# A change to a kernel

A Trainium2 kernel in Tile for eight cores. Each change is traced through the code before it is run; then its result is given, and at the end why.

## The inputs

From the reference program:

~~~python
D_MODEL = 2048
BATCH = 1
SEQ = 1024
DEPTH = 1
HEAD_DIM = 64
N_HEADS_DIL = 12
DIL_PATTERNS = ((128, 1), (512, 4), (2048, 16))
DIL_BLOCK = 128
N_HEADS_GLA = 4
GLA_DK = 128
GLA_DV = 256
GLA_GATE_RANK = 16
GLA_TAU = 16.0
GLA_CHUNK = 64
N_HEADS_MEM = 4
MEM_LEN = 256
REL_BUCKETS = 32
REL_MAX_DIST = 2048
EPS = 1e-6
NEG_INF = -1e30
D_DIL = N_HEADS_DIL * HEAD_DIM
D_GLA_K = N_HEADS_GLA * GLA_DK
D_GLA_V = N_HEADS_GLA * GLA_DV
D_MEM = N_HEADS_MEM * HEAD_DIM
D_MIX = D_DIL + D_GLA_V + D_MEM
IN_SIZES = (D_DIL, D_DIL, D_DIL,
            D_GLA_K, D_GLA_K, D_GLA_V,
            GLA_GATE_RANK,
            D_MEM,
            D_MIX)
D_IN_PROJ = sum(IN_SIZES)
IN_SPLIT_IDX = tuple(int(i) for i in np.cumsum(IN_SIZES)[:-1])
kernel_name = "hybrid_dilated_gla_memory_block"
_drawn_inputs = setup_float32
def setup_float32(seed: int = 0) -> dict:
    key = jax.random.key(0)
    ks = jax.random.split(key, 12)
    nrm = lambda k, shape, s: jax.random.normal(k, shape, jnp.float32) * s
    return {
        "x": nrm(ks[0], (BATCH, SEQ, D_MODEL), 1.0),
        "mem": nrm(ks[1], (BATCH, MEM_LEN, D_MODEL), 1.0),
        "norm_pre_w": 1.0 + nrm(ks[2], (DEPTH, D_MODEL), 0.02),
        "w_in": nrm(ks[3], (DEPTH, D_MODEL, D_IN_PROJ), D_MODEL ** -0.5),
        "rel_bias": nrm(ks[4], (REL_BUCKETS, N_HEADS_DIL), 0.1),
        "w_gla_gate2": nrm(ks[5], (DEPTH, GLA_GATE_RANK, D_GLA_K), GLA_GATE_RANK ** -0.5),
        "b_gla_gate": nrm(ks[6], (DEPTH, D_GLA_K), 0.1),
        "gla_norm_w": 1.0 + nrm(ks[7], (DEPTH, GLA_DV), 0.02),
        "mem_norm_w": 1.0 + nrm(ks[8], (DEPTH, D_MODEL), 0.02),
        "w_mem_kv": nrm(ks[9], (DEPTH, D_MODEL, 2 * D_MEM), D_MODEL ** -0.5),
        "w_out": nrm(ks[10], (DEPTH, D_MIX, D_MODEL), D_MIX ** -0.5),
        "norm_post_w": 1.0 + nrm(ks[11], (DEPTH, D_MODEL), 0.02),
    }
def setup_float32(seed=0):
    import zlib
    import numpy as np
    out = dict(_drawn_inputs(seed))
    spreads = {}
    factors = {'rel_bias': 6.885, 'gla_norm_w': 4.005, 'mem_norm_w': 8.0, 'norm_post_w': 4.111}
    for name, (base, spread) in spreads.items():
        noise = np.random.default_rng([zlib.crc32(name.encode()), seed]).standard_normal(out[name].shape)
        drawn = base * np.exp(spread * noise) if base else spread * noise
        out[name] = __import__('jax').numpy.asarray(drawn.astype(out[name].dtype))
    for name, factor in factors.items():
        out[name] = (out[name] * factor).astype(out[name].dtype)
    return out
def setup_inputs():
    return {k: jnp.asarray(v).astype(jnp.bfloat16) for k, v in setup_float32(0).items()}
~~~

## The kernel

This version passes the check below. Parts that the changes do not touch are left out, as marked.

~~~python
import itertools
import math
import ml_dtypes
import numpy as np
from concourse import bass, mybir
from concourse.libnrt import (
    TRN2_NUM_CORES_PER_NODE,
    PhysicalAddress,
    get_dma_mask_from_physical,
    logical_to_physical_core_id,
)
from concourse.kernels.custom_comms.operand import DstId, remote_transfer
BF16 = mybir.dt.bfloat16
F32 = mybir.dt.float32
AF = mybir.ActivationFunctionType
ALU = mybir.AluOpType
AX = mybir.AxisListType
POOL = mybir.EngineType.Pool
EPS = 1e-6
NEG = -1e30
NH = 3
def input_shard_spec():
    grp = ("core_a", "core_b")
    return {
        "x": (None, "hbm", None),
        "mem": (None, "hbm", None),
        "rel_bias": (None, grp),
        "w_gla_gate2": (None, None, grp),
        "b_gla_gate": (None, grp),
    }
def bucket(dist):
    n = np.maximum(dist, 1).astype(np.float32)
    large = 16 + (
        np.log(n / np.float32(16)) / np.float32(math.log(2048 / 16)) * np.float32(16)
    ).astype(np.int32)
    large = np.minimum(large, 31)
    return np.where(dist < 16, dist, large)
# ... lines 38 to 55 left out
def phys_of(node):
    return [
        logical_to_physical_core_id(lg, node, trn_type="TRN2")
        for lg in range(TRN2_NUM_CORES_PER_NODE)
    ]
def transfer(arm, rank, mask, sem, src, dst):
    lg = arm.logical - arm.logical % 8 + rank
    base = arm.pa.phys - arm.pa.phys % TRN2_NUM_CORES_PER_NODE
# ... lines 64 to 72 left out
        src=src,
        dst=dst,
    )
def legal_mask(arm, rank):
    lg = arm.logical - arm.logical % 8 + rank
    phys = logical_to_physical_core_id(lg % TRN2_NUM_CORES_PER_NODE, arm.node_id_4 & 1, trn_type="TRN2")
    return get_dma_mask_from_physical(arm.pa.phys % TRN2_NUM_CORES_PER_NODE, phys)
def spread(arm, ranks):
    masks, taken = {}, 0
    for k in sorted(ranks, key=lambda k: bin(legal_mask(arm, k)).count("1")):
        free = legal_mask(arm, k) & ~taken
        per = 8 if bin(legal_mask(arm, k)).count("1") == 16 else 4
        mine = [e for e in range(16) if free >> e & 1][:per]
        assert len(mine) == per
        masks[k] = sum(1 << e for e in mine)
        taken |= masks[k]
    return masks
class Plan:
    def __init__(self, banks):
        self.steps, self.banks, self.ahead = {}, banks, 0.0
    def add(self, name, eng, cost, fn, needs=(), bank=None, frees=None, idle=False):
        assert name not in self.steps
        for n in needs:
            assert n in self.steps, (name, n)
        self.steps[name] = dict(name=name, eng=eng, cost=cost, fn=fn, needs=list(needs), bank=bank, frees=frees, idle=idle, ahead=self.ahead)
# ... lines 98 to 137 left out
def kernel(tc, ins, outs):
    nc = tc.nc
    out = outs[0]
    V, S, T, G = nc.vector, nc.scalar, nc.tensor, nc.gpsimd
# ... lines 142 to 165 left out
    ):
        def acc(name, shape=(128, 512), dt=F32):
            return accp.tile(list(shape), dt, name=name, tag="acc")
        turn = itertools.count()
        def tmp(shape, dt, name, bank=None):
            return tmpp.tile(shape, dt, name=name, tag=f"tmp{next(turn) % 5 if bank is None else bank}")
        vpre = sb.tile([16, 128], BF16, name="vpre", tag="th", bufs=2)
# ... lines 173 to 175 left out
        ident = sb.tile([128, 128], BF16, name="ident")
        vecs = sb.tile([35, 128], BF16, name="vecs")
# ... lines 178 to 182 left out
        rb = sb.tile([32, 3], BF16, name="rb")
        gd(out=rb[:], in_=ins["rel_bias"][:, :])
        tab = sb.tile([35, 768], BF16, name="tab", tag="rden0")
        gd(out=tab[:], in_=tab_d[:, :])
        W = w_in[0].rearrange("(k q) c -> q k c", q=128)
        WM = w_mem[0].rearrange("(k q) c -> q k c", q=128)
        Wk = sb.tile([128, 16, 320], BF16, name="Wk", tag="A0")
        Wq = sb.tile([128, 16, 320], BF16, name="Wq", tag="A1")
        Wv = sb.tile([128, 16, 512], BF16, name="Wv", tag="w16")
        Wqk = sb.tile([128, 16, 256], BF16, name="Wqk", tag="Wqk")
        Wg = sb.tile([128, 16, 576], BF16, name="Wg")
        Wm = sb.tile([128, 16, 128], BF16, name="Wm", tag="row", bufs=5)
        xr = [sb.tile([128, 2048], BF16, name=f"xr{t}", tag="row", bufs=5) for t in range(4)]
        def load_v(k0):
            ks = slice(k0, k0 + 8)
            d(out=Wv[:, ks, 0:256], in_=W[:, ks, ds(3328 + 256 * p, 256)])
            d(out=Wv[:, ks, 256:512], in_=W[:, ks, ds(1536 + 192 * p, 256)])
        def load_x(t):
            w = 1024 if t == 0 else 2048
            for c0 in range(0, 2048, w):
                d(out=xr[t][:, c0 : c0 + w], in_=x[0, 128 * t : 128 * t + 128, c0 : c0 + w])
# ... lines 204 to 214 left out
        eps = sb.tile([128, 1], F32, name="eps")
        V.memset(eps[:], EPS)
        onesm = sb.tile([128, 512], BF16, name="onesm")
        G.memset(onesm[:], 1.0)
        reset = sb.tile([128, 512], BF16, name="reset")
        G.memset(reset[:], 1.0)
        G.memset(reset[:, 0:512:64], 0.0)
        vrow = sb.tile([128, 4, 384], BF16, name="vrow")
        vph = sb.tile([128, 4, 384], BF16, name="vph")
        G.memset(vrow[:], 1.0)
        G.memset(vph[:], 1.0)
        mvx = sb.tile([128, 2, 128], BF16, name="mvx")
        G.memset(mvx[:], 1.0)
        nvec = sb.tile([128, 35], F32, name="nvec")
        nwb = sb.tile([128, 16], BF16, name="nwb")
        mwb = sb.tile([128, 16], BF16, name="mwb")
        npre = sb.tile([128, 16], F32, name="npre")
        bg = nvec[:, 34:35]
        def columns():
            vp = tmp([128, 35], BF16, "vp")
            T.transpose(vp[:], vecs[:], ident[0:35, 0:35])
            V.tensor_copy(out=nvec[:], in_=vp[:])
            V.tensor_copy(out=mwb[:], in_=nvec[:, 16:32])
        def pre_columns():
            vp = tmp([128, 16], BF16, "vpp")
            T.transpose(vp[:], vpre[:], ident[0:16, 0:16])
            V.tensor_copy(out=npre[:], in_=vp[:])
            V.tensor_copy(out=nwb[:], in_=vp[:])
        rbx = sb.tile([35, 3, 32], BF16, name="rbx")
        G.memset(rbx[:], 1.0)
        bsrc = sb.tile([96, 2, 384], F32, name="bsrc", tag="st")
        bias1 = sb.tile([128, 3, 256], F32, name="bias1")
        bias23 = sb.tile([128, 3, 256], F32, name="bias23")
        def bias_tiles():
# ... lines 249 to 257 left out
            bd = nc.dram_tensor("bias_scratch", [96, pitch], F32, kind="Internal")
# ... lines 259 to 264 left out
        cst = sb.tile([128, 640], BF16, name="cst")
# ... lines 266 to 268 left out
        rt = sb.tile([128, 2], F32, name="rt")
        d(out=rt[:], in_=rt_d[ds(pid, 1), :, :].rearrange("o q c -> (o q) c"))
        g2w = sb.tile([16, 128], BF16, name="g2w")
        gd(out=g2w[:], in_=ins["w_gla_gate2"][0])
        mr = sb.tile([128, 2048], BF16, name="mr", tag="row", bufs=5)
# ... lines 274 to 278 left out
        def stats_tiles(tag):
            ss = sb.tile([128, 4], F32, name=f"ss_{tag}")
            ja = sb.tile([128, 1024], BF16, name=f"ja_{tag}", tag="PT", bufs=2)
            jv = sb.tile([128, 1024], BF16, name=f"jv_{tag}", tag="PT", bufs=2)
            rstds[tag] = sb.tile([128, 2], F32, name=f"rstd_{tag}")
            return ss, ja, jv, rstds[tag]
        def square_v(jv, row, ss, c, lo, hi):
            V.tensor_tensor_reduce(
                out=jv[:, 0 : hi - lo], in0=row[:, lo:hi], in1=row[:, lo:hi], scale=1.0, scalar=0.0,
                op0=ALU.mult, op1=ALU.add, accum_out=ss[:, c : c + 1],
            )
        def square_s(ja, row, ss, c, lo, hi):
            S.activation(out=ja[:, 0 : hi - lo], in_=row[:, lo:hi], func=AF.Square, accum_out=ss[:, c : c + 1])
        def rsqrt(rstd, ss):
            S.activation(out=rstd[:, 1:2], in_=ss[:, 0:1], func=AF.Ln, scale=1.0 / 2048, bias=rstd[:, 0:1])
            S.activation(out=rstd[:, 1:2], in_=rstd[:, 1:2], func=AF.Exp, scale=-0.5)
        def rest_of(rstd, ss):
            V.tensor_scalar(out=rstd[:, 0:1], in0=ss[:, 1:2], scalar1=1.0 / 2048, scalar2=EPS, op0=ALU.mult, op1=ALU.add)
        def stats(row, tag):
            ss, ja, jv, rstd = stats_tiles(tag)
            square_s(ja, row, ss, 0, 0, 1024)
            square_v(jv, row, ss, 1, 1024, 2048)
            rest_of(rstd, ss)
            rsqrt(rstd, ss)
        def stats_first(row, tag):
            ss, ja, jv, rstd = stats_tiles(tag)
            for h0 in (0, 1024):
                square_s(ja[:, h0 // 2 : h0 // 2 + 512], row, ss, h0 // 512, h0, h0 + 512)
                square_v(jv[:, h0 // 2 : h0 // 2 + 512], row, ss, h0 // 512 + 1, h0 + 512, h0 + 1024)
            V.tensor_reduce(out=ss[:, 0:1], in_=ss[:], axis=AX.X, op=ALU.add)
            S.activation(out=rstd[:, 1:2], in_=ss[:, 0:1], func=AF.Ln, scale=1.0 / 2048, bias=eps[:])
            S.activation(out=rstd[:, 1:2], in_=rstd[:, 1:2], func=AF.Exp, scale=-0.5)
        def scale(row, tag):
            rstd = rstds[tag]
            for c0 in (0, 1024):
                V.tensor_scalar(
                    out=row[:, c0 : c0 + 1024], in0=row[:, c0 : c0 + 1024], scalar1=rstd[:, 1:2], scalar2=None, op0=ALU.mult
                )
        xT = sb.tile([128, 16, 512], BF16, name="xT")
# ... lines 318 to 331 left out
        def xrest(t):
            for i in range(8):
                S.activation(
                    out=xT[:, 8 + i, 128 * t : 128 * t + 128], in_=xps[t][:, i, :], func=AF.Copy, scale=npre[:, 8 + i : 9 + i]
                )
        gv = sb.tile([128, 4, 256], BF16, name="gv")
        kglr = sb.tile([128, 512], BF16, name="kglr")
        k12 = sb.tile([128, 512], BF16, name="k12")
        qz = [sb.tile([128, 512], BF16, name=f"qz{h}") for h in range(4)]
        qb = [sb.tile([128, 512], BF16, name=f"qb{h}") for h in range(3)]
        HP = (slice(64, 128), slice(0, 64), slice(64, 128), slice(0, 64))
        NHP = (slice(0, 64), slice(64, 128), slice(0, 64), slice(64, 128))
# ... lines 344 to 347 left out
        krz = sb.tile([128, 2, 4, 128], BF16, name="krz")
        G.memset(krz[64:128, 0], 0.0)
        G.memset(krz[0:64, 1], 0.0)
        rk12 = sb.tile([128, 512], BF16, name="rk12")
        rk0 = sb.tile([128, 512], BF16, name="rk0")
        rvph = sb.tile([128, 4, 384], BF16, name="rvph")
        rvl = sb.tile([128, 384], BF16, name="rvl")
        rst = sb.tile([128, 256], BF16, name="rst")
        mkvs, rmkv = (sb.tile([128, 128], BF16, name=n) for n in ("mkvs", "rmkv"))
        def mm(o, l, r, k):
            T.matmul(o, l, r, start=(k == 0), stop=(k == 15))
        def full(W_, c0, name):
            ps = acc(name)
            for k in range(16):
                mm(ps[:], W_[:, k, c0 : c0 + 128], xT[:, k, :], k)
            return ps
        jobs, due = [], []
        def job(W_, c0, name, done):
            ps = []
            def step(k):
                if k == 0:
                    ps.append(acc(name))
                mm(ps[0][:], W_[:, k, c0 : c0 + 128], xT[:, k, :], k)
                if k == 15:
                    done(ps[0])
            jobs.extend((step, k) for k in range(16))
        def later(n, fn):
            due.append([n, fn])
        def tick():
            for e in due:
                e[0] -= 1
            for e in [e for e in due if e[0] <= 0]:
                due.remove(e)
                e[1]()
        def fill(n):
            for _ in range(n):
                if jobs:
                    step, k = jobs.pop(0)
                    step(k)
                tick()
        def ph(ap, c):
            return ap[:, c:512:4]
        mg = sb.tile([128, 2, 512], BF16, name="mg")
        md = sb.tile([128, 2, 512], BF16, name="md")
        on = [sb.tile([128, 512], BF16, name=f"on{i}") for i in range(2)]
        vbs = {}
        def vpart(t, k0, k1, c0=0, c1=448):
            if t not in vbs:
                vbs[t] = acc(f"v{t}")
            for k in range(k0, k1):
                T.matmul(
                    vbs[t][:, c0:c1], xT[:, k, 128 * t : 128 * t + 128], Wv[:, k, c0:c1],
                    start=(k == 0 and c0 == 0), stop=(k == 15 and c1 == 448), skip_group_check=True,
                )
        def vout(t):
            vb = vbs[t]
            V.tensor_copy(out=vrow[:, t, 64:192], in_=vb[:, 256:384])
            V.tensor_copy(out=vrow[:, t, 320:384], in_=vb[:, 384:448])
            last = S.copy(out=gv[:, t, :], in_=vb[:, 0:256])
            d(out=vph[32 * t : 32 * t + 32, :, 64:192], in_=vrow[:, t, 64:192])
            d(out=vph[32 * t : 32 * t + 32, :, 320:384], in_=vrow[:, t, 320:384])
            return last
        states = sb.tile([128, 8, 256], BF16, name="states")
# ... lines 411 to 417 left out
        def pair_send(sem, items):
            for arm in tc.SwitchCoreId([POOL], n=128):
                mate = (arm.logical % 8) ^ 1
                cc.remote_dma_fused([transfer(arm, mate, m, cc.sems[sem], a, b) for m, a, b in items])
            cc.wait_inc(cc.sems[sem], 16, acquire=[b for _, _, b in items])
        ENG = {mybir.EngineType.PE, mybir.EngineType.DVE, mybir.EngineType.Activation, mybir.EngineType.Pool}
        order = tc.manual_schedule(engines=ENG)
        order.__enter__()
        warm = sb.tile([128, 512], BF16, name="warm", tag="th", bufs=2)
        V.memset(warm[:], 0.5)
        wp = tmp([128, 512], F32, "wp")
        def warm_up(n):
            for _ in range(n):
                T.matmul(wp[:], warm[:, 0:128], warm[:], start=True, stop=True)
# ... lines 432 to 472 left out
        wo = sb.tile([128, 16, 512], BF16, name="wo", tag="w16")
        memT = sb.tile([128, 16, 128], BF16, name="memT", tag="row", bufs=5)
        def gf(name):
            return sb.tile([128, 512], F32, name=name, tag="gf", bufs=4)
        def keys0(ps):
            S.copy(out=kglr[:], in_=ps[:])
        def keys12(ps):
            nonlocal key_copy
            key_copy = V.tensor_copy(out=k12[:], in_=ps[:])
            pair_send(0, [(0x00FF, k12[:], rk12[:]), (0xFF00, kglr[:], rk0[:])])
        key_copy = None
        kt, qt, qf = (sb.tile([128, 512], BF16, name=n) for n in ("kt", "qt", "qf"))
# ... lines 485 to 491 left out
        def held(after=None, **kw):
            ld = d(**kw)
            tc.add_manual_dep(
                ld.ins, (after or key_copy).ins.name,
                mybir.DependencyInfo(mybir.DependencyClass.Sync, mybir.DependencyReason.DATA),
                reason="keys first",
            )
# ... lines 499 to 503 left out
        def mem_rows(g):
            pt = tmp([128, 8, 128], BF16, f"mtp{g}")
            for i in range(8):
                k = 8 * g + i
                T.transpose(pt[:, i, :], mr[:, 128 * k : 128 * k + 128], ident[:])
            V.tensor_tensor(
                out=memT[:, 8 * g : 8 * g + 8, :], in0=pt[:], in1=mwb[:, 8 * g : 8 * g + 8].unsqueeze(2).to_broadcast([128, 8, 128]), op=ALU.mult
            )
# ... lines 512 to 516 left out
        S.activation(out=az[:], in_=zp[:], func=AF.Abs, bias=bg)
        V.tensor_scalar(out=la[:], in0=zp[:], scalar1=bg, scalar2=0.0, op0=ALU.add, op1=ALU.min)
        fill(3)
        S.activation(out=az[:], in_=az[:], func=AF.Exp, scale=-1.0)
        S.activation(out=az[:], in_=az[:], func=AF.Ln, bias=1.0)
# ... lines 522 to 531 left out
        wpost = sb.tile([128, 512], BF16, name="wpost")
        held(out=wpost[:], in_=ins["norm_post_w"][0:1, ds(512 * p, 512)].to_broadcast([128, 512]))
        V.tensor_tensor_scan(out=cf[:], data0=onesm[:], data1=la[:], initial=0.0, op0=ALU.mult, op1=ALU.add)
        eb, enb, ef = (sb.tile([128, 512], BF16, name=n) for n in ("eb", "enb", "ef"))
        dec = sb.tile([128, 8], F32, name="dec")
        S.activation(out=enb[:], in_=cb[:], func=AF.Exp, scale=-1.0 / 16)
        S.activation(out=eb[:], in_=cb[:], func=AF.Exp, scale=1.0 / 16)
        S.activation(out=dec[:], in_=cb[:, 63:512:64], func=AF.Exp, scale=1.0 / 16)
        S.activation(out=ef[:], in_=cf[:], func=AF.Exp, scale=1.0 / 16)
        bias1m = sb.tile([128, 3, 256], F32, name="bias1m")
# ... lines 542 to 553 left out
        xres = sb.tile([128, 4, 512], BF16, name="xres", tag="row", bufs=5)
# ... lines 555 to 558 left out
        def bank_tile(name, shape, dt, fn):
            def go_(bank):
                t_[name] = tmp(shape, dt, name, bank)
                fn(t_[name])
            return go_
        fills, evacs = [], []
        def project(name, W_, c0, evac, cols=None, shared=False):
            w = cols or slice(0, 512)
            n = w.stop - w.start
            for k in range(0, 16, 512 // n):
                def step(k=k):
                    if k == 0 and not shared:
                        t_[name] = acc(name, (128, n))
                    for i in range(k, k + 512 // n):
                        mm(t_[name][:], W_[:, i, c0 : c0 + 128], xT[:, i, w], i)
# ... lines 574 to 580 left out
        def q_evac(h, bank, prev):
            add(f"qz{h}", "ACT", 0.48, lambda: S.activation(out=qz[h][HP[h], :], in_=t_[bank][HP[h], :], func=AF.Copy, scale=0.125), prev)
            if h < 3:
                add(f"qb{h}", "DVE", 0.35, lambda: V.tensor_copy(
                    out=qb[h][HP[h], :].rearrange("q (b c j) -> q b j c", b=4, c=4),
                    in_=qz[h][HP[h], :].rearrange("q (b j c) -> q b j c", b=4, c=4),
                ), [f"qz{h}"])
        def ev_t2(last):
            q_evac(0, "t2", [last])
            q_evac(3, "t2", [last])
            evacs.append(["qz0", "qz3"])
        def ev_gq(last):
            add("qt", "DVE", 0.6, lambda: V.scalar_tensor_tensor(out=qt[:], in0=t_["gq"][:], scalar=dks, in1=eb[:], op0=ALU.mult, op1=ALU.mult), [last])
            add("qf", "DVE", 0.6, lambda: V.scalar_tensor_tensor(out=qf[:], in0=t_["gq"][:], scalar=dks, in1=ef[:], op0=ALU.mult, op1=ALU.mult), [last])
            evacs.append(["qt", "qf"])
        def ev_t0(last):
            q_evac(1, "t0", [last])
            q_evac(2, "t0", [last])
            evacs.append(["qz1", "qz2"])
        def ev_gk(last):
            add("kt", "DVE", 0.6, lambda: V.tensor_tensor(out=kt[:], in0=t_["gk"][:], in1=enb[:], op=ALU.mult), [last])
            evacs.append(["kt"])
        for q in range(4):
            def mkv_(q=q):
                for k in range(4 * q, 4 * q + 4):
                    mm(t_["mkv"][:], Wm[:, k, :], memT[:, k, :], k)
# ... lines 607 to 613 left out
        def mvp_(t):
            T.transpose(t[:, 0, :], mkvs[64:128, :], ident[64:128, 64:128])
            T.transpose(t[:, 1, :], rmkv[64:128, :], ident[64:128, 64:128])
# ... lines 617 to 620 left out
        def kr_(t):
            for i in range(4):
                T.transpose(t[:, 128 * i : 128 * i + 128], kt[:, 128 * i : 128 * i + 128], ident[:])
# ... lines 624 to 627 left out
        for n in range(8):
            t, hf = divmod(n, 2)
            if hf == 0:
                def up_(u, t=t):
                    for i in range(2):
                        T.matmul(u[:, i, :], krz[:, i, t, :], gv[:, t, :], start=True, stop=True, skip_group_check=True)
                add(f"u{t}", "PE", 0.27, bank_tile(f"u{t}", [128, 2, 256], F32, up_), ["kz0", "kz1"], bank=f"u{t}")
            def tn_(n=n, t=t, hf=hf):
                tn = tns[n] = sb.tile([128, 256], F32, name=f"tn{n}", tag=f"tn{n % 3}")
                u = t_[f"u{t}"][:, hf, :]
                if n == 0:
                    V.tensor_copy(out=tn[:], in_=u)
                else:
                    V.scalar_tensor_tensor(out=tn[:], in0=tns[n - 1][:], scalar=dec[:, n - 1 : n], in1=u, op0=ALU.mult, op1=ALU.add)
            add(f"tn{n}", "DVE", 0.4, tn_, [f"u{t}"] + ([f"tn{n - 1}"] if n else []) + ([f"st{n - 3}"] if n > 2 else []), frees=f"u{t}" if hf else None)
            add(f"st{n}", "ACT", 0.4, lambda n=n: S.activation(out=states[:, n, :], in_=tns[n][:], func=AF.Copy, scale=dec[:, n : n + 1]), [f"tn{n}"])
        def send_states():
            pair_send(2, [(0xFFFF, states[:, 7, :], rst[:])])
            e1.__exit__(None, None, None)
        add("sends", "POOL", 0.3, send_states, ["st7", "sendm"])
        rr = sb.tile([128, 2, 3, 2, 512], BF16, name="rr", tag="st")
        rd, rg = rr[:, 0], rr[:, 1]
        ssr = sb.tile([128, 2, 4, 2], F32, name="ssr")
        e2 = sent = None
        def enter():
            nonlocal e2, cc, sent
            e2 = tc.collective(replica_groups=[list(range(8))], shared_outs=[rr[:], ssr[:, 0, 1:4], x21[:], x31[:]], sems=11, alternate_barrier_sems=True)
            cc = e2.__enter__()
            sent = cc.sems[8]
        def near(arm, rank):
            lm = legal_mask(arm, rank)
            me = arm.logical % 8
            return [e for e in range(16) if lm >> e & 1][(8 * (me // 2 % 2) if bin(lm).count("1") == 16 else 0):][:8]
        def put(sem, pairs, acquire, count, senders=range(8), last=False, wait=True, split=(8,)):
            for arm in tc.SwitchCoreId([POOL], n=512):
                me = arm.logical % 8
                pp_, r = divmod(me, 2)
                if me == 0:
                    if wait:
                        cc.wait_inc(cc.sems[sem], count, acquire=acquire)
                    continue
                if me not in senders:
                    continue
                taken = near(arm, 0)
                masks = [sum(1 << e for e in taken[sum(split[:k]) : sum(split[: k + 1])]) for k in range(len(pairs))]
                cc.remote_dma_fused([
                    transfer(arm, 0, m, cc.sems[sem], src, dst(pp_, r)) for m, (src, dst) in zip(masks, pairs)
                ], local_sem=sent)
                cc.wait_inc(sent, sum(split), acquire_for_writing=[src for src, _ in pairs], block_collective=last)
        fin3 = [sb.tile([128, 4, 512], BF16, name=f"fin3{r}", tag="row", bufs=5) for r in range(2)]
        x21, x31 = (sb.tile([128, 4, 512], BF16, name=f"x{t}1", tag="row", bufs=5) for t in (2, 3))
        sm2, sm3 = (sb.tile([128, 2, 4, 3], F32, name=f"sm{t}") for t in (2, 3))
# ... lines 680 to 682 left out
        for i, z in enumerate((*fin3, sm3, sm2), 2):
            add(f"zero{i}", "POOL", 1.9, lambda z=z: G.memset(z[:], 0.0), ["enter"])
        add("sendx", "POOL", 0.6, lambda: put(
            10, [(xres[:, 2, :], lambda q, r: x21[:, q, :]), (xres[:, 3, :], lambda q, r: x31[:, q, :])],
            [x21[:], x31[:]], 32, senders=(1, 3, 5, 7), split=(4, 4),
        ), ["enter"])
        add("rst", "WIRE", 2.3, lambda: None, ["sends"])
        rstm = sb.tile([128, 256], BF16, name="rstm")
        add("rstm", "DVE", 0.2, lambda: V.tensor_scalar(out=rstm[:], in0=rst[:], scalar1=rt[:, 0:1], scalar2=None, op0=ALU.mult), ["rst"])
        def quad_send(sem, src, dst, acquire):
            for arm in tc.SwitchCoreId([POOL], n=512):
                me = arm.logical % 8
                peers = {j: 2 * ((me // 2) ^ j) + me % 2 for j in (1, 2, 3)}
                masks = spread(arm, peers.values())
                cc.remote_dma_fused([
                    transfer(arm, k, masks[k], cc.sems[sem], src, dst(j)) for j, k in peers.items()
                ], local_sem=sent)
                cc.wait_inc(sent, sum(bin(m).count("1") for m in masks.values()), acquire_for_writing=[src])
            cc.wait_inc(cc.sems[sem], 16, acquire=acquire)
        project("t2", Wq, 0, ev_t2)
        project("gq", Wqk, 128, ev_gq)
        project("t0", Wq, 128, ev_t0)
        def finish(name, bank, olo, mi, val, slot, before=()):
            ov, dv = slice(olo, olo + 64), slice(64 - olo, 128 - olo)
            def ln():
                t_["rd" + name] = sb.tile([128, 512], F32, name=f"rd_{name}", tag="rden" + slot)
                S.activation(out=t_["rd" + name][ov, :], in_=t_[bank][dv, :], func=AF.Ln)
            rd_ = lambda: t_["rd" + name][ov, :]
            add("rl" + name, "ACT", 0.48, ln, [val, *before])
            add("re" + name, "ACT", 0.52, lambda: S.activation(out=rd_(), in_=rd_(), func=AF.Exp, scale=-1.0), ["rl" + name])
            add("on" + name, "DVE", 0.6, lambda: V.tensor_tensor(out=on[mi][ov, :], in0=t_[bank][ov, :], in1=rd_(), op=ALU.mult), ["re" + name], frees=bank)
        def head(h):
            kh, rkh = (kglr, rk0) if h == 0 else (k12, rk12)
            L = M = Mn = J = P = PT = None
            reds = []
            for pi, pair in enumerate(((1, 2), (3, 0), (4, 5), (6, 7))):
# ... lines 719 to 735 left out
                for i, u in enumerate(pair):
                    def red(i=i, u=u, bank=bank):
                        nonlocal L, M
                        if L is None:
                            L = sb.tile([128, 8, 256], F32, name=f"L{h}", tag=f"A{h % 2}")
                            M = sb.tile([128, 8], F32, name=f"M{h}", tag="M", bufs=3)
                        bt = bias23[:, h, :] if u > 3 else (bias1m if u == 0 else bias1)[:, h, :]
                        V.tensor_tensor_reduce(
                            out=L[:, u, :], in0=t_[bank][:, i, :], in1=bt, scale=1.0, scalar=-3e38,
                            op0=ALU.add, op1=ALU.max, accum_out=M[:, u : u + 1],
                        )
                    before = [f"P{h - 2}{k}" for k in range(8)] if h > 1 else []
                    add(f"r{h}{u}", "DVE", 0.345, red, [bank] + before, frees=bank if i else None)
                    reds.append(f"r{h}{u}")
            def maxima():
                nonlocal Mn
                Mn = sb.tile([128, 8], BF16, name=f"Mn{h}", tag="Mn", bufs=3)
                V.tensor_scalar(out=Mn[:], in0=M[:], scalar1=-1.0, scalar2=None, op0=ALU.mult)
            def exchange(mp):
                for b in range(4):
                    T.matmul(mp[:, b, :], selt[:, b, :], Mn[:], start=True, stop=True, skip_group_check=True)
            def joint():
                nonlocal J
                J = sb.tile([128, 8], F32, name=f"J{h}", tag="J", bufs=3)
                mp = t_[f"mp{h}"]
                for c in range(4):
                    cs = slice(32 * c, 32 * c + 32)
                    V.tensor_tensor(out=J[cs, 0:4], in0=Mn[cs, 0:4], in1=mp[cs, :, 4 + c], op=ALU.min)
                    V.tensor_tensor(out=J[cs, 4:8], in0=Mn[cs, 4:8], in1=mp[cs, :, c], op=ALU.min)
# ... lines 765 to 767 left out
            for u in range(8):
                def expo(u=u):
                    nonlocal P
                    if P is None:
                        P = sb.tile([128, 8, 256], BF16, name=f"P{h}", tag=f"P{h % 2}")
                    S.activation(out=P[:, u, :], in_=L[:, u, :], func=AF.Exp, bias=J[:, u : u + 1])
                add(f"P{h}{u}", "ACT", 0.4, expo, [f"J{h}"] + ([f"w{h - 2}{g}" for g in range(2)] if h > 1 else []))
            for g in range(2):
                def turned(pp, g=g):
                    for i in range(4):
                        for s_ in range(2):
                            T.transpose(pp[:, i, s_, :], P[:, 4 * g + i, 128 * s_ : 128 * s_ + 128], ident[:])
                def keep(g=g):
                    nonlocal PT
                    if PT is None:
                        PT = sb.tile([128, 8, 2, 128], BF16, name=f"PT{h}", tag=f"PTh{h % 2}")
                    V.tensor_copy(out=PT[:, 4 * g : 4 * g + 4], in_=t_[f"w{h}{g}"][:])
                add(f"w{h}{g}", "PE", 0.53, bank_tile(f"w{h}{g}", [128, 4, 2, 128], BF16, turned), [f"P{h}{4 * g + i}" for i in range(4)], bank=f"w{h}{g}")
                add(f"pt{h}{g}", "DVE", 0.6, keep, [f"w{h}{g}"] + ([f"val{h - 2}"] if h > 1 else []), frees=f"w{h}{g}")
            def values(ob):
                hv = slice(128 * h, 128 * h + 128)
                for u in (1, 2, 3, 0, 4, 5, 6, 7):
# ... lines 790 to 796 left out
                    for s_ in range(2):
                        T.matmul(
                            od, vs[s_], PT[:, u, s_, :],
                            start=(u == 1 and s_ == 0), stop=(u == 7 and s_ == 1),
                            skip_group_check=True,
                        )
# ... lines 803 to 807 left out
        Pm = sb.tile([128, 4, 256], BF16, name="Pm", tag="PT", bufs=2)
        PTm = sb.tile([128, 4, 2, 128], BF16, name="PTm", tag="PT", bufs=2)
        for g in range(2):
            def mlog(lp, g=g):
                for i in range(2):
                    t = 2 * g + i
                    for c, keys in enumerate((mkvs, rmkv)):
                        T.matmul(
                            lp[:, i, 128 * c : 128 * c + 128], qz[3][:, 128 * t : 128 * t + 128], keys[:],
                            start=True, stop=True, skip_group_check=True,
                        )
            def mmax(g=g):
                t_[f"nm{g}"] = sb.tile([128, 2], F32, name=f"nm{g}", tag="nm", bufs=4)
                V.tensor_reduce(out=t_[f"nm{g}"][:], in_=t_[f"lm{g}"][:], axis=AX.X, op=ALU.max, negate=True)
# ... lines 822 to 827 left out
        def mturn(pp):
            for t in range(4):
                for s_ in range(2):
                    T.transpose(pp[:, t, s_, :], Pm[:, t, 128 * s_ : 128 * s_ + 128], ident[:])
        def mval(ob):
            for s_ in range(2):
                T.matmul(ob[:].rearrange("q (a b) -> q a b", b=128), mvx[:, s_, :], PTm[:, :, s_, :], start=(s_ == 0), stop=(s_ == 1))
# ... lines 835 to 838 left out
        def scores(ap_):
            for t in range(4):
                sl = slice(128 * t, 128 * t + 128)
                T.matmul(ap_[:, sl], kt[:, sl], qt[:, sl], start=True, stop=True, skip_group_check=True)
        at = sb.tile([128, 512], BF16, name="at")
# ... lines 844 to 848 left out
        def square_tile(i):
            sq[i] = sb.tile([128, 512], BF16, name=f"sq{i}", tag="th", bufs=2)
            return sq[i][:]
        gn = [sb.tile([128, 512], BF16, name=f"gn{i}", tag=("eb", "enb")[i]) for i in range(2)]
        for i in range(2):
            def outs_(g_, i=i):
                dv = slice(128 * i, 128 * i + 128)
                for t in range(4):
                    sl = slice(128 * t, 128 * t + 128)
                    T.matmul(g_[:, sl], gv[:, t, dv], at[:, sl], start=(t == 0), stop=False, skip_group_check=True)
                for n in range(1, 8):
                    sl = slice(64 * n, 64 * n + 64)
                    T.matmul(g_[:, sl], states[:, n - 1, dv], qt[:, sl], start=False, stop=False, skip_group_check=True)
                T.matmul(g_[:], rstm[:, dv], qf[:], start=False, stop=True, skip_group_check=True)
            add(f"go{i}", "PE", 0.77, bank_tile(f"go{i}", [128, 512], F32, outs_), ["at", "rstm", "qf", "st6"], bank=f"go{i}")
        def rounded():
            t_["gob"] = sb.tile([128, 512], BF16, name="gob", tag="PT", bufs=2)
            V.tensor_copy(out=t_["gob"][:], in_=t_["go0"][:])
        add("gob", "DVE", 0.6, rounded, ["go0", "ppm"])
        add("sq0", "DVE", 0.33, lambda: V.tensor_tensor(out=square_tile(0), in0=t_["gob"][:], in1=t_["gob"][:], op=ALU.mult), ["gob"])
        add("sq1", "ACT", 0.48, lambda: S.activation(out=square_tile(1), in_=t_["go1"][:], func=AF.Square), ["go1"])
        def sums(ssp):
            T.matmul(ssp[:], onesm[:, 0:128], sq[0][:], start=True, stop=True)
        add("sqs", "DVE", 0.33, lambda: V.tensor_tensor(out=sq[0][:], in0=sq[0][:], in1=sq[1][:], op=ALU.add), ["sq0", "sq1"])
        add("ssp", "PE", 0.27, bank_tile("ssp", [128, 512], F32, sums), ["sqs"], bank="ssp")
        grs = gf("grs")
        add("gr0", "ACT", 0.57, lambda: S.activation(out=grs[:], in_=t_["ssp"][:], func=AF.Ln, scale=1.0 / 256, bias=eps[:]), ["ssp"], frees="ssp")
# ... lines 876 to 884 left out
        def gate_tile(i, kind):
            if "gx" not in t_:
                t_["gx"] = sb.tile([128, 2, 4, 512], BF16, name="gx", tag="Wqk")
            return t_["gx"][:, kind, i, :]
        th_ = [gf("th23"), gf("th01")]
        N_ = 0.06 + 256 / 950
        A_ = 0.06 + 256 / 1100
        def gate(i, hf, cols, other, ready, dst, land, sem):
            name = f"gp{i}{hf}"
            src = dst[:, cols]
            g = lambda: gate_tile(i, 0)[:, cols]
            b = lambda: gate_tile(i, 1)[:, cols]
            e = th_[i < 2][:, 256 * (i % 2) : 256 * (i % 2) + cols.stop - cols.start]
            def ev(last):
                if hf == 0:
                    add(f"g{name}", "DVE", N_, lambda: V.tensor_scalar(out=g(), in0=t_[name][:], scalar1=-60.0, scalar2=None, op0=ALU.max), [last])
                    add(f"e{name}", "ACT", A_, lambda: S.activation(out=e, in_=g(), func=AF.Exp, scale=-1.0), [f"g{name}"])
                    add(f"l{name}", "ACT", A_, lambda: S.activation(out=e, in_=e, func=AF.Ln, bias=1.0), [f"e{name}"])
                    add(f"b{name}", "ACT", A_, lambda: S.activation(out=b(), in_=e, func=AF.Exp, scale=-1.0), [f"l{name}"])
                    add(f"o{name}", "DVE", 0.2, lambda: V.tensor_tensor(out=g(), in0=g(), in1=other[:, cols], op=ALU.mult), [f"e{name}"] + ready)
                    add(f"m{name}", "DVE", 0.2, lambda: V.tensor_tensor(out=src, in0=b(), in1=g(), op=ALU.mult), [f"b{name}", f"o{name}"])
                    evacs.append([f"g{name}"])
                else:
                    add(f"b{name}", "ACT", A_, lambda: S.activation(out=b(), in_=t_[name][:], func=AF.Tanh, scale=0.5), [last, "tanh"])
                    add(f"g{name}", "DVE", N_, lambda: V.scalar_tensor_tensor(out=g(), in0=t_[name][:], scalar=0.5, in1=other[:, cols], op0=ALU.mult, op1=ALU.mult), [last, f"b{name}"] + ready, frees=name if i > 1 else None)
                    add(f"m{name}", "DVE", N_, lambda: V.scalar_tensor_tensor(out=src, in0=b(), scalar=1.0, in1=g(), op0=ALU.add, op1=ALU.mult), [f"b{name}", f"g{name}"])
                    if i < 2:
                        evacs.append([f"g{name}", f"b{name}"])
                add(f"send{name}", "POOL", 0.3, lambda: quad_send(sem, src, lambda j: land[:, j - 1, cols], [land[:, :, cols]]), [f"m{name}", "enter"])
                add(f"wire{name}", "WIRE", 4.0 if hf == 0 else 2.0, lambda: None, [f"send{name}"])
            return ev
        for hf in range(2):
            rows = slice(256 * hf, 256 * hf + 256)
            if hf == 1:
                add("tanh", "ACT", 1.3, lambda: S.preload_act_table_set("exp_and_others"), [f"bgp{i}0" for i in range(4)] + ["rem", "reh0", "reh1", "reh2"])
            for i, c0 in ((2, 320), (3, 448), (1, 0), (0, 128)):
                if hf == 1 and i < 2:
                    rows = slice(256, 384)
                other, ready, dst, land = {
# ... lines 924 to 927 left out
                }[i]
                project(f"gp{i}{hf}", Wg, c0, gate(i, hf, rows, other, ready, dst, land, 4 * hf + i), rows, shared=hf == 1 and i > 1)
        plan.run({"DVE": 1.5, "ACT": 2.0})
        S.preload_act_table_set("natural_log_exp_and_others")
        fin2 = [sb.tile([128, 4, 512], BF16, name=f"fin2{r}", tag=f"P{r}") for r in range(2)]
        for z in fin2:
            V.memset(z[:], 0.0)
        x20 = sb.tile([128, 4, 512], BF16, name="x20", tag="PTh0")
        yr = sb.tile([128, 4], F32, name="yr")
        yw = {}
        def yk(y, t, j, i, first=False, last=False, cols=slice(0, 512)):
            src = (md if i < 2 else mg)[:, i % 2, :] if j == 0 else (rd if i < 2 else rg)[:, j - 1, i % 2, :]
            T.matmul(y[:], src[:, 128 * t : 128 * t + 128], wo[:, 4 * j + i, cols], start=first, stop=last)
        snd2, snd3 = (sb.tile([128, 512], BF16, name=f"snd{t}", tag=("eb", "enb")[t - 2]) for t in (2, 3))
        def norm_steps(t):
            tr = sb.tile([128, 1], F32, name=f"tr{t}", tag="nm", bufs=4)
            V.tensor_reduce(out=tr[:], in_=ssr[:, t].rearrange("q a b -> q (a b)"), axis=AX.X, op=ALU.add)
            S.activation(out=yr[:, t : t + 1], in_=tr[:], func=AF.Ln, scale=1.0 / 2048, bias=eps[:])
            yield
            S.activation(out=yr[:, t : t + 1], in_=yr[:, t : t + 1], func=AF.Exp, scale=-0.5)
            V.scalar_tensor_tensor(
                out=xres[:, t, :], in0=yw[t][:], scalar=yr[:, t : t + 1], in1=xres[:, t, :], op0=ALU.mult, op1=ALU.add
            )
            yield
        def send_rows(t, sem, rows=slice(0, 128)):
            put(
                sem, [(xres[rows, t, :], lambda q, r: fin[r][t][rows, 512 * q : 512 * q + 512])],
                [fin[0][t][rows, 512:2048], fin[1][t][rows]], 56,
            )
        def square_rows(c, src, w, to):
            jk = sb.tile([128, 512], BF16, name=f"jk{c}", tag="th", bufs=2)
            return S.activation(out=jk[:, 0:w], in_=src, func=AF.Square, accum_out=to)
        def send_rows_by_relay(t, sem, sem2):
            for arm in tc.SwitchCoreId([POOL], n=512):
                me = arm.logical % 8
                pp_, r = divmod(me, 2)
                dst = fin[r][t][:, 512 * pp_ : 512 * pp_ + 512]
                if me == 0:
                    cc.wait_inc(cc.sems[sem], 40, acquire=[
                        fin[0][t][:, 1024:1536], fin[1][t][:, 0:512], fin[1][t][:, 1024:1536],
                        fin[0][t][0:64, 512:1024], fin[1][t][0:64, 512:1024],
                    ])
                    continue
                rows_ = slice(0, 64 if pp_ == 1 else 128)
                to, s_ = (me - 2, sem2) if pp_ == 3 else (0, sem)
                cc.remote_dma_fused([
                    transfer(arm, to, sum(1 << e for e in near(arm, to)), cc.sems[s_], xres[rows_, t, :], dst[rows_])
                ], local_sem=sent)
                cc.wait_inc(sent, 8, acquire_for_writing=[xres[rows_, t, :]])
        def send_late(t, sem):
            rows_, cols = slice(64, 128), slice(512, 1024)
            for arm in tc.SwitchCoreId([POOL], n=512):
                me = arm.logical % 8
                pp_, r = divmod(me, 2)
                if me == 0:
                    cc.wait_inc(cc.sems[sem], 16, acquire=[fin[0][t][rows_, cols], fin[1][t][rows_, cols]])
                elif pp_ == 1:
                    cc.remote_dma_fused([
                        transfer(arm, 0, sum(1 << e for e in near(arm, 0)), cc.sems[sem], xres[rows_, t, :], fin[r][t][rows_, cols])
                    ], local_sem=cc.sems[10])
                    cc.wait_inc(cc.sems[10], 8, acquire_for_writing=[xres[rows_, t, :]])
        def relay(t, sem):
            for arm in tc.SwitchCoreId([POOL], n=512):
                me = arm.logical % 8
                pp_, r = divmod(me, 2)
                if me == 0:
                    cc.wait_inc(cc.sems[sem], 16, acquire=[fin[0][t][:, 1536:2048], fin[1][t][:, 1536:2048]])
                elif pp_ == 2:
                    rows_ = fin[r][t][:, 1536:2048]
                    cc.wait_inc(cc.sems[sem], 8, acquire=[rows_])
                    cc.remote_dma_fused([
                        transfer(arm, 0, sum(1 << e for e in near(arm, 0)), cc.sems[sem], rows_, rows_)
                    ], local_sem=cc.sems[10])
                    cc.wait_inc(cc.sems[10], 8, acquire_for_writing=[rows_])
        def piece(t, cols, name):
            y = acc(name, (128, cols.stop - cols.start))
            n = [(j, i) for i in (2, 3, 1, 0) for j in range(4)]
            for q, (j, i) in enumerate(n):
                yk(y, t, j, i, first=q == 0, last=q == 15, cols=cols)
            return y
        def rows(t):
            yw[t] = gf(f"yw{t}")
            for k, cols in enumerate((slice(0, 384), slice(384, 512))):
                y = piece(t, cols, f"y{t}{k}")
                square_rows(10 * t + k, y[:], cols.stop - cols.start, ssr[:, t, 0, k : k + 1])
                V.tensor_tensor(out=yw[t][:, cols], in0=y[:], in1=wpost[:, cols], op=ALU.mult)
            quad_send(t or 9, ssr[:, t, 0], lambda j: ssr[:, t, j], [ssr[:, t, 1:4]])
        def raw_rows(t, k, cols, last=False):
            y = piece(t, cols, f"y{t}{k}")
            snd, sm, fin_ = raw[t][:3]
            def data():
                V.tensor_tensor(out=snd[:, cols], in0=y[:], in1=wpost[:, cols], op=ALU.mult)
                put(4 + t, [(snd[:, cols], lambda q, r: fin_[r][:, q, cols])], [], 0, wait=False, last=last and t == 3)
            def sums():
                square_rows(10 * t + k, y[:], cols.stop - cols.start, sm[:, 0, 0, k : k + 1])
                if last:
                    put(
                        6 if t == 2 else 12, [(sm[:, 0, 0], lambda q, r: sm[:, r, q])], [sm[:, 0, 1:4], sm[:, 1]], 7,
                        wait=t == 3, split=(1,),
                    )
            for step in (sums, data) if last and t == 3 else (data, sums):
                step()
        def await_rows(t, pieces):
            sm, fin_ = raw[t][1:3]
            put(
                4 + t, [], [fin_[0][:, 1:4], fin_[1][:]] + ([sm[:, 0, 1:4], sm[:, 1]] if t == 2 else []),
                56 * pieces + (7 if t == 2 else 0), senders=(),
            )
        turned = [(0, 0), (0, 1), (0, 2), (0, 3)]
        rs, dg, blocks = {}, {}, {}
        def stats(t):
            sm = raw[t][1]
            q3 = rs[t] = sb.tile([128, 2], F32, name=f"q{t}")
            V.tensor_reduce(out=q3[:], in_=sm[:].rearrange("q r a b -> q r (a b)"), axis=AX.X, op=ALU.add)
            S.activation(out=q3[:], in_=q3[:], func=AF.Ln, scale=1.0 / 2048, bias=eps[:])
            S.activation(out=q3[:], in_=q3[:], func=AF.Exp, scale=-0.5)
        def diagonal(t):
            dg[t] = sb.tile([128, 128], BF16, name=f"dg{t}")
            S.activation(out=dg[t][:], in_=ident[:], func=AF.Copy, scale=rs[t][:, 0:1])
        def x_part(t, ns=range(4)):
            for n in ns:
                r, q = turned[n]
                blocks[t, n] = acc(f"blk{t}{n}") if t == 3 and n else tmp([128, 512], F32, f"blk{t}{n}", n if t == 2 else 4)
                T.matmul(blocks[t, n][:], ident[:], raw[t][3 + r][:, q, :], start=True, stop=False, skip_group_check=True)
        def y_part(t, ns=range(4)):
            snd, _, fin_ = raw[t][:3]
            for n in ns:
                r, q = turned[n]
                T.matmul(blocks[t, n][:], dg[t][:], fin_[r][:, q, :] if r or q else snd[:], start=False, stop=True, skip_group_check=True)
        def dve_blocks(t, qs):
            fin_, x1_ = raw[t][2], raw[t][4]
            for q in qs:
                V.scalar_tensor_tensor(
                    out=x1_[:, q, :], in0=fin_[1][:, q, :], scalar=rs[t][:, 1:2], in1=x1_[:, q, :], op0=ALU.mult, op1=ALU.add
                )
        def pool_blocks(t, rq):
            for r, q in rq:
                y_, x_ = raw[t][2][r][:, q, :], raw[t][3 + r][:, q, :]
                G.tensor_tensor(out=y_, in0=y_, in1=rs[t][:, r : r + 1].to_broadcast([128, 512]), op=ALU.mult)
                G.tensor_tensor(out=x_, in0=x_, in1=y_, op=ALU.add)
        def act_blocks(t, ns):
            for n in ns:
                r, q = turned[n]
                S.copy(out=raw[t][3 + r][:, q, :], in_=blocks[t, n][:])
        def late_projs():
            lp = {}
            for i, c0 in ((1, 0), (0, 128)):
                lp[i] = tmp([128, 128], F32, f"gp{i}2", i)
                for k in range(16):
                    mm(lp[i][:], Wg[:, k, c0 : c0 + 128], xT[:, k, late], k)
            return lp
        late = slice(384, 512)
        x30 = sb.tile([128, 4, 512], BF16, name="x30", tag="Wqk")
        raw = {2: (snd2, sm2, fin2, x20, x21), 3: (snd3, sm3, fin3, x30, x31)}
        def late_gates(lp):
            gx2 = sb.tile([128, 2, 2, 128], BF16, name="gx2", tag="PT", bufs=2)
            g, b = ([gx2[:, kind, i, :] for i in range(2)] for kind in range(2))
            e = [th_[1][:, 256 * i : 256 * i + 128] for i in range(2)]
            def low(i):
                V.tensor_scalar(out=g[i], in0=lp[i][:], scalar1=-60.0, scalar2=None, op0=ALU.max)
            def exp(i):
                S.activation(out=e[i], in_=g[i], func=AF.Exp, scale=-1.0)
            def ln(i):
                S.activation(out=e[i], in_=e[i], func=AF.Ln, bias=1.0)
            def times(i):
                V.tensor_tensor(out=g[i], in0=g[i], in1=on[i][:, late], op=ALU.mult)
            def send(i):
                V.tensor_tensor(out=md[:, i, late], in0=b[i], in1=g[i], op=ALU.mult)
                quad_send(3 if i else 9, md[:, i, late], lambda j: rd[:, j - 1, i, late], [rd[:, :, i, late]])
# ... lines 1097 to 1106 left out
            times(0)
            ln(0)
            next(norm)
            send_rows_by_relay(1, 5, 2)
            S.activation(out=b[0], in_=e[0], func=AF.Exp, scale=-1.0)
            send(0)
        for t in range(2):
            rows(t)
            if t == 0:
                e2.__exit__(None, None, None)
                f0, f1 = (sb.tile([128, 2, 2048], BF16, name=f"fin{t}", tag=f"A{t}") for t in range(2))
                fin = [[f0[:, r], f1[:, r]] for r in range(2)]
                e3 = tc.collective(
                    replica_groups=[list(range(8))],
                    shared_outs=[rd[:, :, :, late], ssr[:, 1, 1:4], f0[:], f1[:], fin2[0][:], fin2[1][:], fin3[0][:], fin3[1][:], sm2[:, 0, 1:4], sm2[:, 1], sm3[:, 0, 1:4], sm3[:, 1]],
                    sems=13,
                    alternate_barrier_sems=True,
                )
                cc = e3.__enter__()
                sent = cc.sems[8]
                d(out=x20[:].rearrange("q a b -> q (a b)"), in_=x[0, 256:384, :])
                d(out=x30[:].rearrange("q a b -> q (a b)"), in_=x[0, 384:512, :])
            if t == 0:
                for _ in norm_steps(0):
                    pass
        send_rows(0, 4)
        late_gates(late_projs())
        raw_rows(2, 0, slice(0, 256))
        raw_rows(2, 1, slice(256, 512), last=True)
        relay(1, 2)
        send_late(1, 11)
        await_rows(2, 2)
        stats(2)
        diagonal(2)
# ... lines 1141 to 1143 left out
        dve_blocks(2, (1,))
        raw_rows(3, 2, slice(384, 512), last=True)
        for n in range(4):
            x_part(2, (n,))
# ... lines 1148 to 1151 left out
        pool_blocks(2, ((1, 3),))
        await_rows(3, 3)
        stats(3)
        diagonal(3)
# ... lines 1156 to 1181 left out
~~~

## The check

Each version is built for the chip and then run in the instruction-level simulator with its race detector on. The run must end, and the outputs must be finite and agree with the reference within bounds. A version can fail by a data race, a semaphore race, a deadlock, NaN or inf, wrong values, a read of memory that it has not written, or a refusal by the build. The simulator fills memory that was never written with NaN and refuses most reads of bytes that still belong to an earlier tile. Tile gives a tile its slot at its first write; tiles of one tag take their slots in the order in which the code first writes them, while other ready work may be reordered; a deadlock over slots is found when the kernel is built.

## Change 1, to the kernel above

~~~diff
--- before.py
+++ after.py
@@ -954,9 +954,10 @@
                 sem, [(xres[rows, t, :], lambda q, r: fin[r][t][rows, 512 * q : 512 * q + 512])],
                 [fin[0][t][rows, 512:2048], fin[1][t][rows]], 56,
             )
-        def square_rows(c, src, w, to):
-            jk = sb.tile([128, 512], BF16, name=f"jk{c}", tag="th", bufs=2)
-            return S.activation(out=jk[:, 0:w], in_=src, func=AF.Square, accum_out=to)
+        def square_rows(c, src, w, to, junk=None):
+            if junk is None:
+                junk = sb.tile([128, 512], BF16, name=f"jk{c}", tag="th", bufs=2)[:, 0:w]
+            return S.activation(out=junk, in_=src, func=AF.Square, accum_out=to)
         def send_rows_by_relay(t, sem, sem2):
             for arm in tc.SwitchCoreId([POOL], n=512):
                 me = arm.logical % 8
@@ -1021,12 +1022,12 @@
             def sums():
                 square_rows(10 * t + k, y[:], cols.stop - cols.start, sm[:, 0, 0, k : k + 1])
                 if last:
-                    put(
-                        6 if t == 2 else 12, [(sm[:, 0, 0], lambda q, r: sm[:, r, q])], [sm[:, 0, 1:4], sm[:, 1]], 7,
-                        wait=t == 3, split=(1,),
-                    )
-            for step in (sums, data) if last and t == 3 else (data, sums):
+                    put(t + 10 if t == 2 else 13, [(sm[:, 0, 0], lambda q, r: sm[:, r, q])], [sm[:, 0, 1:4], sm[:, 1]], 7, split=(1,))
+            for step in (sums, data) if last else (data, sums):
                 step()
+        def await_rows(t, pieces):
+            fin_ = raw[t][2]
+            put(4 + t, [], [fin_[0][:, 1:4], fin_[1][:]], 56 * pieces, senders=())
         def await_rows(t, pieces):
             sm, fin_ = raw[t][1:3]
             put(
@@ -1119,7 +1120,7 @@
                 e3 = tc.collective(
                     replica_groups=[list(range(8))],
                     shared_outs=[rd[:, :, :, late], ssr[:, 1, 1:4], f0[:], f1[:], fin2[0][:], fin2[1][:], fin3[0][:], fin3[1][:], sm2[:, 0, 1:4], sm2[:, 1], sm3[:, 0, 1:4], sm3[:, 1]],
-                    sems=13,
+                    sems=14,
                     alternate_barrier_sems=True,
                 )
                 cc = e3.__enter__()
~~~

### Trace

1. The hunks, in order.
 - `square_rows` gains `junk=None`. When it is None, the output is a tile of tag `th` sliced `[:, 0:w]`; otherwise it is the given operand.
 - In `raw_rows`, the sums' `put` moves from semaphore 6 (t=2) or 12 (t=3) to 12 (t=2) or 13 (t=3). `wait=t == 3` is dropped, so core 0 now waits there for t=2 as well.
 - The step order becomes sums before data for the last piece of both t values.
 - A new `await_rows` is inserted, waiting only for `56 * pieces` with `acquire` limited to `fin_`. It stands above the old `def await_rows`, which is kept as context.
 - The third collective goes from `sems=13` to `sems=14`.

2. `square_rows`: do any operands change? The printed callers pass four arguments: `square_rows(10 * t + k, y[:], ..., ssr[:, t, 0, k : k + 1])` and the one with `sm[:, 0, 0, k : k + 1]`. With `junk` None the tile is allocated with the same shape, tag and `bufs=2`, and the activation writes `jk[:, 0:w]` as before. The `th` sequence changes only where the step order changes, and `data()` allocates no `th` tile. This hunk has no effect on values.

3. Semaphore indices: are they in range? `t + 10 if t == 2 else 13` gives 12 for t=2 and 13 for t=3. With `sems=14` the indices run 0 to 13. Printed users inside the third collective are `send_rows(0, 4)`, the relay on 5 and 2, `quad_send` on 1, 3 and 9, `send_late` on 11, local counts on 8 and 10, data on 6 and 7, and sums on 12 and 13. No two purposes collide on 12 or 13, so the range and the sharing close here.

4. The sums for t=2, by hand. `raw_rows(2, 1, slice(256, 512), last=True)` runs `sums()` first. `square_rows` writes `sm[:, 0, 0, 1:2]`; element 0 was written by `raw_rows(2, 0, ...)`, and element 2 holds the zero from `zero5` (`sm2`). The `put` has `split=(1,)`, so `masks` has one engine bit and each of the seven senders (cores 1 to 7) contributes 1. Core 0 takes `cc.wait_inc(cc.sems[12], 7, ...)`, and 7 x 1 = 7. Senders wait `sent` for `sum(split)` = 1. That wait can be met; all senders reach it without depending on core 0's later work in the printed lines.

5. The same for t=3. `raw_rows(3, 2, slice(384, 512), last=True)` sends to 13, and core 0 waits there for 7. The order was already sums then data for t=3, and `last=last and t == 3` still marks the data put as the blocking one. The count agrees.

6. Swapping data and sums for t=2: is there a hazard over `y`? `sums` reads `y` on ScalarE and `data` reads it on VectorE, in the same PSUM bank. The Trainium skill's PSUM page says two engines on one bank and quadrant collide, but Tile serializes same-bank pairs of two engines, so either order is ordered. Both read only. That suspicion closes.

7. Which `await_rows` is live? The new text defines `def await_rows(t, pieces)` with `fin_ = raw[t][2]` and `56 * pieces`. Directly below it stands the retained `def await_rows(t, pieces):` with `sm, fin_ = raw[t][1:3]`. Both are local functions of `kernel` with one name, so the second binding replaces the first before any call. The calls `await_rows(2, 2)` and `await_rows(3, 3)` come later, so they run the old body with `56 * pieces + (7 if t == 2 else 0)`.

8. What does the old body demand for t=2? It calls `put(6, [], [...], 56 * 2 + 7, senders=())`. With `me == 0` and `wait` left True, core 0 executes `cc.wait_inc(cc.sems[6], 119, ...)`. Other cores have `me not in senders` and continue.

9. What is sent to semaphore 6 in this collective?
 - `raw_rows(2, 0, slice(0, 256))`: `put(4 + t, ..., wait=False)` with the default `split=(8,)`. Seven senders with 8 engines each give 56.
 - `raw_rows(2, 1, slice(256, 512), last=True)`: another 56.
 - In the former code the sums added 7 x 1 = 7 on index 6, making 119, the constant in the old body. Now those 7 go to index 12.
 The total is 112.

10. Is the unit right, one increment per engine of the mask? The other constants confirm it: `send_rows` waits 56 for seven senders of 8; `send_rows_by_relay` waits 40 for cores 1 to 5 at 8 each; `send_late` waits 16 for two at 8. The body of `transfer` is partly left out, but these counts fix the increment. So 112 stands against 119.

11. Could another printed or later instruction supply the missing 7? Semaphore 6 in the second collective carried the gate send `4 * hf + i` = 6 (i=2, hf=1), with its own 16 consumed by `quad_send` under a different `cc`. In the third collective no printed line besides `put(4 + t, ...)` with t=2 uses index 6. Columns 0 to 512 of t=2 are complete after the two pieces, so no third t=2 piece exists to send. Some lines after `diagonal(2)` are left out, but they follow the wait.

12. What follows on core 0? Pool is under `manual_schedule`, and the wait at 119 sits ahead of `stats(2)`, whose `tensor_reduce` reads the acquired `sm`, and ahead of `await_rows(3, 3)`. With 112 arrivals the wait never passes; nothing after it on Pool runs, and the outputs of those rows are never produced.

13. The second call, `await_rows(3, 3)`, asks for 56 x 3 = 168 with no 7 added, which matches three pieces if reached. Only the t=2 wait is short.

14. Weighing. Acquiring `sm2` twice, at index 12 and again at index 6, is only a repeated ordering and no printed line forbids it. The fault certain on every schedule is that the shadowing old definition waits for 119 on a semaphore that receives 112. The forecast is that core 0 hangs at `await_rows(2, 2)`.

Verdict before the run: it deadlocks (chance of passing: 4 in 100).

### Result

The version deadlocked.

~~~text
concourse.bass_interp.DeadlockException: Deadlock detected!
 Core 0 deadlocked waiting for Sem117 (DVE_88), sem=178 is_ge 179 in instruction I-20464
 Core 0 deadlocked waiting for Sem111 (collective_10_88), sem=128 is_ge 135 in instruction I-58416
~~~

## Trying a fix

Steps 7 to 11 found this: the retained `await_rows` shadows the new one. The second line's 135 against 128 is 119 against 112 above the 16 counted earlier on index 6. The missing 7 go to index 12. `DVE_88` at 178 of 179 is likely a consequence.

~~~diff
--- before.py
+++ after.py
@@ -1029,10 +1029,4 @@
             fin_ = raw[t][2]
             put(4 + t, [], [fin_[0][:, 1:4], fin_[1][:]], 56 * pieces, senders=())
-        def await_rows(t, pieces):
-            sm, fin_ = raw[t][1:3]
-            put(
-                4 + t, [], [fin_[0][:, 1:4], fin_[1][:]] + ([sm[:, 0, 1:4], sm[:, 1]] if t == 2 else []),
-                56 * pieces + (7 if t == 2 else 0), senders=(),
-            )
         turned = [(0, 0), (0, 1), (0, 2), (0, 3)]
         rs, dg, blocks = {}, {}, {}
~~~

With the old definition gone, core 0 announces 112 on index 6, exactly what two pieces from seven senders supply, and 7 on each of indices 12 and 13. `stats` reads `sm` behind its own count; readers of `fin_` wait for the data count. Three pieces give 168 for t=3. No tile or semaphore is added. What remains is a race among the reordered sends on `sent`, or something in the left-out tail, that the deadlock hid. Chance of passing: 88 in 100.

The patched version passed the check.

The patched version passed, so index 6 gains what the remaining definition asks; it was not run on a chip. The patch cures the fault and gives up no part of the change. "the 16 counted earlier on index 6" states as fact an origin that no run shows. The 168 for t=3 leans partly on left-out calls of `raw_rows`; the pass bears it out. No other place needs mending.

## Why change 1 failed

Two `def`s of one name in `kernel` are two assignments, and a call runs the one bound last. An announced count has to be met by increments on that same semaphore. Before the change, one definition stood there and the sums for t=2 went to the index on which it counted them. The end of the kernel waits for every announced count, so the shortfall could not pass unseen. A chip would be harmed too: by the code no instruction sends those 7, so core 0 would stall for ever.

The trace in hindsight. The forecast was right. Steps 7 and 9 decided it, with the count of 119 in step 8.

Step 8, "core 0 executes `cc.wait_inc(cc.sems[6], 119, ...)`", is false: the call only declares the count, and later accesses to `fin_` and `sm` wait.

Step 12, "nothing after it on Pool runs", is false for the same reason: without `block_collective=True` no Pool wait is made, and the dependents of the acquired buffers stall. Step 14, "core 0 hangs at `await_rows(2, 2)`", inherits this. Steps 1, 4 and 5 make the same slip where core 0 or a sender "waits" at a `put` of sums: those calls, too, only declare a count, since core 0's call in `put` passes no `block_collective`, and for the senders a `put` of sums leaves `last` at False. In step 11, "they follow the wait" is no ground for setting the left-out lines aside, because the declaration holds back neither core 0's later sends nor those of the other cores.

The result settles steps 10 and 11: the gap is exactly 7, and no left-out line supplies it. Step 10 leaned on the partly omitted `transfer`, cross-checked by printed counts. The patched version no longer acquires `sm2` twice.

To carry over. When a change moves sends to another semaphore and rewrites the function that waits, check which definition the calls reach, then recount the increments on the old index against the count that definition announces.
